# A change to a kernel

A Trainium2 kernel in Tile. Each change is traced through the code before it is run; then its result is given, and at the end why.

## The inputs

From the reference program:

~~~python
D_MODEL = 1024
BATCH = 1
SEQ = 512
DEPTH = 1
GRID_W = 64
HEAD_DIM = 64
A_HEADS = D_MODEL // (2 * HEAD_DIM)
A_KV_HEADS = A_HEADS // 4
A_WINDOW = 128
A_BLOCK = 128
B_HEADS = D_MODEL // (2 * HEAD_DIM)
B_KH_MAX = 8
B_KW = 16
D_FF = 4 * D_MODEL
EPS = 1e-6
A_WIDTH = A_HEADS * HEAD_DIM
A_KV_WIDTH = A_KV_HEADS * HEAD_DIM
B_WIDTH = B_HEADS * HEAD_DIM
IN_WIDTH = A_WIDTH + 2 * A_KV_WIDTH + 3 * B_WIDTH + 2 * D_MODEL
DEPTH_2 = 2
N_Q_HEADS = 8
N_KV_HEADS = 2
GQA_GROUP = N_Q_HEADS // N_KV_HEADS
ATTN_WIDTH = N_Q_HEADS * HEAD_DIM
KV_WIDTH = N_KV_HEADS * HEAD_DIM
N_CONV_GROUPS = 8
CONV_WIDTH = N_CONV_GROUPS * HEAD_DIM
MIX_WIDTH = ATTN_WIDTH + CONV_WIDTH
CONV_K = 3
WINDOW = 128
BLOCK = 128
D_FF_2 = 2816
NORM_EPS = 1e-6
Q_END = ATTN_WIDTH
K_END = Q_END + KV_WIDTH
V_END = K_END + KV_WIDTH
CB_END = V_END + CONV_WIDTH
CC_END = CB_END + CONV_WIDTH
CH_END = CC_END + CONV_WIDTH
IN_WIDTH_2 = CH_END
_drawn_inputs = setup_inputs
def setup_inputs(seed=0):
    out = dict(first_inputs(seed))
    for name, value in second_inputs(seed + 1).items():
        if name != "x":
            out[name + "_2"] = value
    return out
def setup_inputs(seed=0):
    import zlib
    import numpy as np
    out = dict(_drawn_inputs(seed))
    spreads = {}
    factors = {'norm_mix': 5.75,
     'b_gate': 21.407,
     'sink': 8.0,
     'rpb': 4.143,
     'attn_sink_2': 3.43,
     'norm_mlp': 6.297}
    for name, (base, spread) in spreads.items():
        noise = np.random.default_rng([zlib.crc32(name.encode()), seed]).standard_normal(out[name].shape)
        drawn = base * np.exp(spread * noise) if base else spread * noise
        out[name] = __import__('jax').numpy.asarray(drawn.astype(out[name].dtype))
    for name, factor in factors.items():
        out[name] = (out[name] * factor).astype(out[name].dtype)
    return out
~~~

## The kernel

This version passes the check below. Parts that the changes do not touch are left out, as marked.

~~~python
from contextlib import ExitStack
import numpy as np
import concourse.bass as bass
import concourse.tile as tile
from concourse import mybir
from concourse._compat import with_exitstack
F32 = mybir.dt.float32
F32R = mybir.dt.float32r
AF = mybir.ActivationFunctionType
ALU = mybir.AluOpType
PSUM = bass.MemoryType.PSUM
P = 128
S = 512
H = S // 2
D = 1024
KC = D // P
HD = 64
EPS = 1e-6
BIG = 1.0e30
QS = HD ** -0.5
UNIT = 1024
RAW_BUFS = 5
RING = 7
AHEAD = 5
LAG1, LAG2 = 1, 2
MID = 0.5
SLACK = (0.3, 0.2)
STEP = 2
WAIT = (1, 0)
NORM = {"mlp": (8, 10), (0, "ffn1"): (6, 8), (0, "ffn2"): (7, 10), (1, "ffn1"): (7, 10), (1, "ffn2"): (7, 10)}
PLAIN = {"mlp": 1, (0, "ffn1"): 2, (0, "ffn2"): 1, (1, "ffn1"): 1, (1, "ffn2"): 1}
ORDER = [0, 1, 4, 2, 5, 3, 6, 7]
VEC_NAMES = [("norm_mix", 0), ("norm_mlp", 0), ("norm_final", None),
             ("ffn1_norm_2", 0), ("ffn1_norm_2", 1), ("mix_norm_2", 0), ("mix_norm_2", 1),
             ("ffn2_norm_2", 0), ("ffn2_norm_2", 1), ("final_norm_2", None)]
VEC = {v: i for i, v in enumerate(VEC_NAMES)}
V_BG = 8 * len(VEC_NAMES)
V_CV = V_BG + 16
V_N = V_CV + 24
PRODUCTS = (1, 2, 6, 7, 5, 4, 3)
MIX1_HEAD = [("qa", 0), ("ka",), ("va",)]
FILL_AB = [("qa", 1), ("qa", 3), ("ga", 0), ("ga", 1), ("qa", 2), ("ga", 2), ("vb", 0), ("ga", 3), ("ga", 4),
# ... lines 43 to 45 left out
GB_ORDER = []
# ... lines 47 to 50 left out
FILL_C = [("q", 1), ("cc", 0), ("ch", 0), ("q", 2), ("cb", 0), ("cc", 1), ("ch", 1), ("q", 3), ("cc", 3),
          ("cb", 1), ("cc", 2), ("ch", 2), ("cb", 2), ("ch", 3), ("cb", 3)]
def cut(sizes):
    ends = np.cumsum(sizes)
    return [list(range(e - n, e)) for e, n in zip(ends, sizes)]
SLICES1 = cut([4, 4, 6, 6, 6, 6])
SLICES2 = cut([4, 6, 5, 7])
def ffn_order(name, slices, pairs):
    steps = []
    first = pairs(slices[0])
    plain = min(PLAIN[name], len(first) - 1)
    todo = [("R", p, j) for p in first[:plain] for j in range(4)]
    todo += [("P", p, k) for p in first[plain:] for k in PRODUCTS]
    for i, step in enumerate(todo):
        steps += [("norm", h) for h in range(2) if NORM[name][h] == i] + [step]
    for s in range(1, len(slices)):
        ps = pairs(slices[s])
        atoms = [("D", s - 1, n, part) for n in range(KC) for part in range(2)]
        wait = WAIT[slices is SLICES2] if s == 1 else 0
        places, done = 3 * len(ps) - wait, 0
        for i, p in enumerate(ps):
            for j, group in enumerate(((1, 2), (6, 7), (5, 4))):
                steps += [("P", p, k) for k in group]
                upto = len(atoms) * max(0, 3 * i + j + 1 - wait) // places
                steps += atoms[done:upto]
                done = upto
            steps.append(("P", p, 3))
    s = len(slices) - 1
    steps += [("D", s, n, 0) for n in ORDER[:2]]
    for i in range(KC):
        steps += [("D", s, ORDER[i], 1)] + [("D", s, n, 0) for n in ORDER[i + 2:i + 3]]
    return steps
def pairs1(ms):
    return [ms[i] for i in range(0, len(ms), 2)]
def pairs2(ms):
    return list(ms)
def _two_heads(base, c):
    a = np.arange(HD)
    return np.concatenate([base + HD * c + a, base + HD * (c + 4) + a])
def _block(base, c):
    return base + P * c + np.arange(P)
# ... lines 92 to 96 left out
    def tile_(key, arr, layer, r, c, parts=(0, 1)):
        blocks[key] = (arr, layer, r, [c])
        items.extend((key, p) for p in parts)
    for key in MIX1_HEAD + FILL_AB + GB_ORDER:
# ... lines 101 to 110 left out
    def ffn(name, slices, pairs, ups, down, layer):
        for step in ffn_order(name, slices, pairs):
            if step[0] in ("P", "R"):
                key = (name,) + step[:2]
                blocks[key] = (None, layer, rows, ups(step[1]))
                items.append((key, step[2]))
            elif step[0] == "D":
                key = (name, "D", step[1], step[2])
                blocks[key] = (down, layer, np.concatenate([_block(0, k) for k in slices[step[1]]]), [_block(0, step[2])])
                items.append((key, step[3]))
# ... lines 121 to 134 left out
    for key, _ in items:
        if key in where:
            continue
        arr, layer, r, cols = blocks[key]
# ... lines 139 to 151 left out
def pair_unit(unit, blocks):
    return unit[0][0] in ("w_up", "ffn1_wg_2", "ffn1_wu_2", "ffn2_wg_2", "ffn2_wu_2")
def dist_a():
    d = np.abs(np.arange(P)[:, None] + P - np.arange(3 * P)[None, :]).astype(np.float32)
    return np.where(d <= 128, d, BIG).astype(np.float32)
def dist_c():
    d = np.arange(P)[:, None] + P - np.arange(2 * P)[None, :]
    return np.where((d >= 0) & (d < 128), d, BIG).astype(np.float32)
def mask_b():
    out = np.zeros((P, 2, 48), np.float32)
    for v, i in enumerate((0, 3)):
        c = np.arange(16) + 16 * i
        start = np.clip(c - 8, 0, 48)
        ca = np.arange(48) + 16 * (i - 1)
        ok = (ca[None] >= start[:, None]) & (ca[None] < start[:, None] + 16)
        out[:, v] = np.repeat(np.where(ok, 0.0, -BIG).astype(np.float32), 8, axis=0)
    return out.reshape(P, 2 * 48)
@with_exitstack
def two_blocks(ctx, tc, plan, xT, wstream, vecs, sinks, rpb_g, dists, masks, outT):
    nc = tc.nc
    items, blocks, units, where = plan
    cst = ctx.enter_context(tc.tile_pool(name="cst", bufs=1))
    slot_p = ctx.enter_context(tc.tile_pool(name="slot", bufs=1))
    raw_p = ctx.enter_context(tc.tile_pool(name="raw", bufs=RAW_BUFS))
    wt_p = ctx.enter_context(tc.tile_pool(name="wt", bufs=RING))
    ft_p = ctx.enter_context(tc.tile_pool(name="ft", bufs=5))
    at_p = ctx.enter_context(tc.tile_pool(name="at", bufs=3))
    sm_p = ctx.enter_context(tc.tile_pool(name="sm", bufs=3))
    acc_p = ctx.enter_context(tc.tile_pool(name="acc", bufs=3, space=PSUM))
    y_p = ctx.enter_context(tc.tile_pool(name="yp", bufs=1, space=PSUM))
    sp_p = ctx.enter_context(tc.tile_pool(name="sp", bufs=2, space=PSUM))
    ctx.enter_context(tc.manual_schedule())
    xt = cst.tile([P, KC, S], F32, name="xt")
    x = [xt[:, n, :] for n in range(KC)]
    whole, slot = [None] * 52, [None] * 52
    def use_slot(i, dtype):
        whole[i] = slot_p.tile([P, S if i < 50 else 768], dtype, tag=f"r{i}", name=f"r{i}")
        slot[i] = whole[i][:, :S]
        return slot[i]
    for i in range(52):
        use_slot(i, F32R)
    inv = cst.tile([P, S], F32, name="inv")
    inv2 = cst.tile([P, S], F32, name="inv2")
    vec = cst.tile([P, V_N], F32, name="vec")
    ident = cst.tile([P, P], F32, name="ident")
    ones = cst.tile([P, P], F32, name="ones")
    onec = cst.tile([P, 1], F32, name="onec")
    dummy = cst.tile([P, 1], F32, name="dummy")
    epst = cst.tile([P, 1], F32, name="epst")
    dst = cst.tile([P, 640], F32, name="dst")
    msk = cst.tile([P, 2, 48, 1], F32, name="msk")
    snk = cst.tile([P, 3, 8], F32, name="snk")
    nsnk = cst.tile([P, 3, 8], F32, name="nsnk")
    hbg = cst.tile([P, 16], F32, name="hbg")
    gfg = cst.tile([P, KC], F32, name="gfg")
    sqa = inv
    free = list(range(16, 52))
    plain = set()
    def take(n, late=False):
        ids = [i for i in free if i >= 28] if late else list(free)
        got = ids[:n]
        assert len(got) == n, "no free slot"
        for i in got:
            free.remove(i)
        return got
    def give(ids):
        for i in ids:
            if i in plain:
                plain.remove(i)
                use_slot(i, F32R)
        free.extend(ids)
        free.sort()
    def as_f32(i):
        plain.add(i)
        return use_slot(i, F32)
    def pair_of(ids):
        return slot[ids[0]], slot[ids[1]]
    xh = [slot[2 * n] for n in range(KC)]
# ... lines 230 to 234 left out
        lo, hi = slice(0, H), slice(H, S)
# ... lines 236 to 240 left out
    raw, ready, live, sums_of, uses, combined = {}, {}, set(), {}, {}, set()
    for key, _ in items:
        for u, _ in where[key]:
            uses[u] = uses.get(u, 0) + 1
    def load_unit():
        u = st["unit"]
        if u >= len(units):
            return
        st["unit"] += 1
        w = sum(len(b[2]) for b in units[u])
        r = raw_p.tile([P, UNIT], F32, tag="raw", name=f"raw{u}")
        src = wstream[st["off"]: st["off"] + P * w].rearrange("(p f) -> p f", p=P)
        st["off"] += P * w
        nc.sync.dma_start(r[:, :w], src)
        raw[u] = r
    def parts_of(key, part):
        nk = len(blocks[key][2]) // P
        h = nk // 2
        return (0, h) if part == 0 else (h, nk)
# ... lines 260 to 263 left out
        key, part = items[idx]
# ... lines 265 to 273 left out
    def split_item(idx):
        key, part = items[idx]
        combine(idx)
        h = wt_p.tile([P, S], F32R, tag="wh", name=f"wh{idx}")
        lo = wt_p.tile([P, S], F32R, tag="wl", name=f"wl{idx}")
# ... lines 279 to 295 left out
        ready[idx] = (h, lo)
        for u, _ in where[key]:
# ... lines 298 to 307 left out
    def split_to(idx):
        oldest = min(live) if live else st["next"]
        idx = min(idx, oldest + RING - 1, len(items) - 1)
        while st["split"] <= idx:
            split_item(st["split"])
            st["split"] += 1
    def item(key, part, ahead=None):
        idx = st["next"]
        assert items[idx] == (key, part), (items[idx], (key, part))
        live.add(idx)
        split_to(idx + (AHEAD if ahead is None else ahead))
        st["next"] += 1
        return idx
    def done(idx):
        live.discard(idx)
        ready.pop(idx)
    class hid_of:
        def __init__(self, hid, ms):
            self.hid, self.ms = hid, ms
        def __len__(self):
            return len(self.ms)
        def __getitem__(self, k):
            return pair_of(self.hid[self.ms[k]])
    class Tile:
        def __init__(self, key, opnd, pool=None):
            self.key, self.opnd, self.n, self.got = key, opnd, 0, {}
            self.left = [b - a for a, b in (parts_of(key, 0), parts_of(key, 1))]
            pool, tag = pool or (acc_p, "acc")
            name = "_".join(str(k) for k in key).replace("(", "").replace(")", "")
            self.ps = bank(name) if tag == "sp" else pool.tile([P, S], F32, tag=tag, name=name)
        def fetch(self, part):
            self.got[part] = item(self.key, part)
        def mm(self, order):
            for kc in order:
                part = 0 if kc < parts_of(self.key, 0)[1] else 1
                for p in range(part + 1):
                    if p not in self.got:
                        self.fetch(p)
                h, lo = ready[self.got[part]]
                k0, k1 = parts_of(self.key, part)
                c = slice((kc - k0) * P, (kc - k0) * P + P)
                hx, lx = self.opnd[kc]
                self.n += 1
                end = self.n == len(self.opnd)
                nc.tensor.matmul(self.ps, h[:, c], hx, start=(self.n == 1), stop=False)
                nc.tensor.matmul(self.ps, h[:, c], lx, start=False, stop=False)
                nc.tensor.matmul(self.ps, lo[:, c], hx, start=False, stop=end)
                self.left[part] -= 1
                if self.left[part] == 0:
                    done(self.got[part])
        def mm_part(self, part):
            k0, k1 = parts_of(self.key, part)
            self.mm(range(k0, k1))
    deferred, evacs, spaced = [], [], []
    def flush():
        todo, deferred[:] = deferred[:], []
        for f in todo:
            f()
    def evacuate():
        todo, evacs[:] = evacs[:], []
        for _, f in todo:
            f()
    def linear(key, opnd, evac, pool=None, before=None):
        t = Tile(key, opnd, pool)
        t.mm(range(len(opnd)))
        flush()
        if before:
            before()
        evac(t.ps)
    def halves(key, opnd, evac):
        held = {}
        n = len(opnd)
        def step(k):
            def f():
                if k == 0:
                    held["t"] = Tile(key, opnd)
                held["t"].mm(range(k, min(k + STEP, n)))
                if k + STEP >= n:
                    flush()
                    evacuate()
                    evacs.append((key, lambda: evac(held["t"].ps)))
            return f
        return [step(k) for k in range(0, n, STEP)]
    def linear2(keys, opnd, evs, order, late, after=None):
        n_e = len(order) - late
        t0 = Tile(keys[0], opnd)
# ... lines 394 to 418 left out
    def ft(name):
        return ft_p.tile([P, S], F32, tag="ft", name=name)
    def big(tag, name):
        return at_p.tile([P, 768], F32, tag=tag, name=name)
    def split_act(src, hi, lo):
        nc.scalar.copy(hi, src)
        nc.vector.tensor_tensor(lo, src, hi.bitcast(F32), ALU.subtract)
    def bank(name, wide=False):
        t = sp_p.tile([P, 1024], F32, tag="sp", name=name)
        return t if wide else t[:, :512]
    def bank_y(name):
        return y_p.tile([P, 512], F32, tag="y", name=name)
    sums, xg = {}, {}
    sq_slots, late_sums = [], []
    def square_slot():
        sq_slots.extend(take(1, late=True))
        return as_f32(sq_slots[-1])
    def squares(n, acc, key, scale=None, adder=None, apart=KC, alone=False):
        own = ORDER.index(n) >= apart
        sq = square_slot() if own else acc if n == 0 else ft(f"sq{key}{n}")
        if scale is None:
            nc.scalar.activation(sq, x[n], AF.Square)
        else:
            nc.scalar.activation(sq, x[n], AF.Square, scale=scale)
        held = sq_slots[-1:] if own else []
        def total():
            sums[key] = [acc]
            if n:
                (adder or nc.vector).tensor_tensor(acc, acc, sq, ALU.add)
            for i in held:
                sq_slots.remove(i)
                give([i])
        def add():
            if own and alone:
                sums.setdefault(key, []).append(sq)
            elif own:
                late_sums.append(total)
            else:
                total()
        return add
    def prep(n, gcols, adder=None):
        g = gcols[:, n:n + 1]
        nc.scalar.activation(xh[n], x[n], AF.Copy, scale=g)
        add = squares(n, sqa, "a", adder=adder)
        nc.vector.scalar_tensor_tensor(xl[n], x[n], g, xh[n].bitcast(F32), ALU.mult, ALU.subtract)
        add()
    def prep_last(n, gcols):
        add = squares(n, sqa, "a", apart=7, alone=True)
        nc.scalar.activation(x[n], x[n], AF.Copy, scale=gcols[:, n:n + 1])
        add()
    def prep_pairs(n, gcols, second=None):
        g = gcols[:, n:n + 1]
        s = xs[n % 4]["slots"]
        lo, hi = slice(0, H), slice(H, S)
        def square():
            return squares(n, sqa, "a", None if second is None else second[:, n:n + 1], apart=4)
        if n < 4:
            t = big("bias", f"xg{n}")
            d = t[:, 2 * H:]
            xg[n] = t[:, :S]
            nc.scalar.activation(s[0][:, lo], x[n][:, lo], AF.Copy, scale=g)
            nc.vector.tensor_tensor(d, x[n][:, hi], x[n][:, lo], ALU.subtract)
            nc.scalar.activation(s[0][:, hi], d, AF.Copy, scale=g)
            nc.vector.scalar_tensor_tensor(s[1][:, lo], x[n][:, lo], g, s[0][:, lo].bitcast(F32), ALU.mult, ALU.subtract)
            nc.scalar.activation(t[:, lo], d, AF.Copy, scale=g)
            nc.scalar.activation(t[:, hi], x[n][:, hi], AF.Copy, scale=g)
            add = square()
            nc.vector.scalar_tensor_tensor(s[1][:, hi], d, g, s[0][:, hi].bitcast(F32), ALU.mult, ALU.subtract)
        else:
            t = ft(f"t23_{n}")
            u = ft(f"t4_{n}")
            nc.scalar.activation(s[2], x[n], AF.Copy, scale=g)
            nc.vector.scalar_tensor_tensor(t.rearrange("p (a q) -> p a q", a=2), x[n][:, None, hi].to_broadcast([P, 2, H]), g,
                                           xg.pop(n - 4).rearrange("p (a q) -> p a q", a=2), ALU.mult, ALU.subtract)
            nc.scalar.copy(s[4], t)
            nc.vector.scalar_tensor_tensor(u[:, lo], x[n][:, lo], g, t[:, lo], ALU.mult, ALU.subtract)
            nc.vector.scalar_tensor_tensor(s[3], x[n], g, s[2].bitcast(F32), ALU.mult, ALU.subtract)
            nc.scalar.copy(s[6][:, lo], u[:, lo])
            nc.vector.tensor_tensor(s[5], t, s[4].bitcast(F32), ALU.subtract)
            add = square()
            nc.vector.tensor_tensor(s[6][:, hi], u[:, lo], s[6][:, lo].bitcast(F32), ALU.subtract)
        add()
        if second is not None:
            if n == 0:
                xg["f"] = square_slot()
            squares(n, xg["f"], "f", apart=4)()
    def var_of(vp, *keys):
        for m, key in enumerate(keys):
            two = sums.pop(key)
            for i in range(4):
                for j, acc in enumerate(two):
                    nc.tensor.matmul(vp[:, 4 * m + i:4 * m + i + 1], acc[:, P * i:P * i + P], onec,
                                     start=(j == 0), stop=(j == len(two) - 1))
        assert not late_sums
        give(sq_slots)
        sq_slots.clear()
        return vp
    def diagonal(v4):
        dg = ft("dg")
        nc.vector.tensor_tensor(dg.rearrange("p (i t) -> p i t", i=4), ident[:, None, :].to_broadcast([P, 4, P]),
                                v4[:, :, None].to_broadcast([P, 4, P]), ALU.mult)
        return dg
    def spread(dg, sp):
        nc.tensor.matmul(sp, ones, dg, start=True, stop=True)
        return sp
    def make_inv(new_bank=bank, copy=True):
        vp = var_of(new_bank("varp"), "a")
        v4 = sm_p.tile([P, 4], F32, tag="v4", name="v4")
        nc.scalar.activation(v4, vp[:, 0:4], AF.Sqrt, bias=epst)
        nc.vector.reciprocal(v4, v4)
        dg = diagonal(v4)
        def second():
            sp = spread(dg, new_bank("spread"))
            if copy:
                nc.scalar.copy(inv, sp)
            return sp
        return second
    def preload(func):
        nc.scalar.activation(dummy, epst, func)
    def vcols(key):
        o = 8 * VEC[key]
        return vec[:, o:o + 8]
    def make_attention(kind, q, k, v, y, bias_of, sink_idx, band):
        def keys(i):
            return [i + b for b in band if 0 <= i + b < 4]
        state = {}
        def qk(s):
            c, i = divmod(s, 4)
            ks = keys(i)
            n = P * len(ks)
            sp = bank(f"s{kind}{s}", True).rearrange("p (g k) -> p g k", g=2)
            qh, ql = q(c)
            kh, kl = k(c)
            w = max(n, 2 * P)
            sl = slice(P * ks[0], P * ks[0] + w)
            for g in range(2):
                r = slice(HD * g, HD * g + HD)
                qs = slice(P * i, P * i + P)
                for j, (a, b) in enumerate(((qh, kh), (qh, kl), (ql, kh))):
                    nc.tensor.matmul(sp[:, g, :w], a[r, qs], b[r, sl], start=(j == 0), stop=(j == 2))
            bt = bias_of(c, i)
            t = big("t", f"t{kind}{s}").rearrange("p (g k) -> p g k", g=2)
            mx = sm_p.tile([P, 8], F32, tag="mx", name=f"mx{kind}{s}")
# ... lines 562 to 574 left out
        def soft(s):
# ... lines 576 to 578 left out
            den = sm_p.tile([P, 4], F32, tag="den", name=f"den{kind}{s}")
# ... lines 580 to 582 left out
            def rest():
                if sink_idx is not None:
                    nc.vector.tensor_tensor(den[:, 0:2], den[:, 0:2], mx[:, 6:8], ALU.add)
                nc.vector.reciprocal(den[:, 2:4], den[:, 0:2])
                for g in range(2):
                    nc.vector.tensor_scalar(t[:, g, :n], t[:, g, :n], den[:, 2 + g:3 + g], None, ALU.mult)
            return rest
        def tr(s):
            t, mx, n, ks = state[s]
            pp = bank(f"pt{kind}{s}", True)
            pv = pp.rearrange("p (j g q) -> p j g q", g=2, q=P)
            for j in range(len(ks)):
                for g in range(2):
                    nc.tensor.transpose(pv[:, j, g, :], t[:, g, P * j:P * j + P], ident)
            w = 256 * len(ks)
            ids = take(2, late=True) if len(band) == 2 else [50, 51]
            split_act(pp[:, :w], whole[ids[0]][:, :w], whole[ids[1]][:, :w])
            state[s] = ks, ids
# ... lines 601 to 620 left out
        return qk, soft, tr, pv_
    def run_attention(steps, fillers, needs, head=1, late=False):
        n = len(steps)
        lag = LAG2 if late else LAG1
        slots = n + lag + 1
        hold = [] if late else [50, 51]
        assert all(i in free for i in hold)
# ... lines 628 to 631 left out
        def fill():
            if not parts:
                key, c, make = queue.pop(0)
                fs = make()
                parts.extend((key if i == len(fs) - 1 else None, c / len(fs), f) for i, f in enumerate(fs))
            key, c, f = parts.pop(0)
            cost[0] += c
            f()
            have.add(key)
        def fill_to(share, slack):
            while (queue or parts) and cost[0] < total * share - slack:
                fill()
        for _ in range(2 * head):
# ... lines 645 to 669 left out
        give(hold)
    def scaled(ps, name, scale=1.0):
        t = ft(name)
        if scale == 1.0:
            nc.vector.tensor_tensor(t, ps, inv, ALU.mult)
        else:
            nc.vector.scalar_tensor_tensor(t, ps, scale, inv, ALU.mult, ALU.mult)
        return t
    def scaled_by_columns(ps, name, scale=1.0):
        t = ft(name)
        nc.vector.scalar_tensor_tensor(
            t.rearrange("p (c r) -> p r c", r=8), ps.rearrange("p (r c) -> p r c", r=8), scale,
            inv.rearrange("p (r c) -> p r c", r=8), ALU.mult, ALU.mult)
        return t
    def ev_split(ids, scale=1.0, turn=scaled):
        def f(ps):
            split_act(turn(ps, "evs", scale), slot[ids[0]], slot[ids[1]])
        return f
    def ev_v(ids, turn=scaled):
        def f(ps):
            t = turn(ps, "evv")
            def to_tokens():
                vp = bank("vtr")
                for j in range(4):
                    nc.tensor.transpose(vp[:, P * j:P * j + P], t[:, P * j:P * j + P], ident)
                split_act(vp, slot[ids[0]], slot[ids[1]])
            deferred.append(to_tokens)
        return f
    def y_plain(ids, frees, when_done=None):
        def f(c, ip, yp):
            if c not in ids:
                ids[c] = take(2, late=True)
            hi, lo = pair_of(ids[c])
            cs = slice(256 * ip, 256 * ip + 256)
            for g in range(2):
                r = slice(HD * g, HD * g + HD)
                src = yp[r, :, g, :]
                nc.scalar.copy(hi[r, cs].rearrange("p (a q) -> p a q", a=2), src)
                nc.vector.tensor_tensor(lo[r, cs].rearrange("p (a q) -> p a q", a=2), src,
                                        hi[r, cs].rearrange("p (a q) -> p a q", a=2).bitcast(F32), ALU.subtract)
            if ip == 1:
                give(frees(c))
                if c == 3 and when_done is not None:
                    when_done.append(True)
        return f
    def ev_res(n, scale, prepare):
        def f(ps):
            nc.vector.scalar_tensor_tensor(x[n], ps, scale, x[n], ALU.mult, ALU.add)
            if prepare:
                prepare(n)
        return f
# ... lines 721 to 728 left out
    for _ in range(RAW_BUFS - 2):
# ... lines 730 to 754 left out
    def ev_ga(n):
        def f(ps):
            nc.scalar.activation(mg[n], scaled(ps, "evg"), AF.Tanh, scale=0.5, bias=hbg[:, n:n + 1])
        return f
    def ev_pa(n):
        def f(ps):
            nc.vector.scalar_tensor_tensor(mg[n], mg[n], 1.0, ps, ALU.add, ALU.mult)
        return f
    gbt = {}
    def ev_gb(n):
        def f(ps):
            gbt[n] = t = scaled(ps, f"gb{n}")
            nc.scalar.activation(t, t, AF.Tanh, scale=0.5, bias=hbg[:, 8 + n:9 + n])
        return f
# ... lines 769 to 784 left out
    def alibi(kind, d0, w):
        def f(c, i):
            if (kind, c) not in bias_cache:
                bt = big("bias", f"al{kind}{c}").rearrange("p (g k) -> p g k", g=2)
                for g in range(2):
                    nc.vector.tensor_scalar(bt[:, g, :w], dst[:, d0:d0 + w], -(2.0 ** -(c + 4 * g + 1)), None, ALU.mult)
                bias_cache[(kind, c)] = bt
            bt = bias_cache[(kind, c)]
            return bt[:, :, P:] if i == 0 else bt
        return f
    def ids_pair(ids):
        return lambda c: pair_of(ids[c])
    def rpb_load(c, v):
        bt = big("bias", f"bb{c}{v}").rearrange("p (g k) -> p g k", g=2)
        nc.gpsimd.dma_start(bt, rpb_g[c, v % 2].rearrange("p (g n) -> p g n", g=2))
        bias_cache[(c, v)] = bt
# ... lines 801 to 805 left out
        lo, hi = (P, 384) if i == 0 else (0, 256) if i == 3 else (0, 384)
# ... lines 807 to 820 left out
    def needs_ab(s):
        c = s % 16 // 4
        if s < 16:
            return [("qa", c)] if c else []
        return [("qb", c), ("kb", c), ("vb", c)]
# ... lines 826 to 828 left out
    give([i for c in range(4) for i in ya[c]])
    mo = [take(2, late=True) for _ in range(KC)]
    def ev_pb(n):
        def f(ps):
            t = gbt.pop(n)
            nc.vector.scalar_tensor_tensor(
                t.rearrange("p (r c) -> p r c", r=8), t.rearrange("p (r c) -> p r c", r=8), 1.0,
                ps.rearrange("p (c r) -> p r c", r=8), ALU.add, ALU.mult)
            nc.vector.tensor_tensor(t, mg[n], t, ALU.add)
            nc.gpsimd.dma_start(x[n], xv[:, n, :])
            split_act(t, slot[mo[n][0]], slot[mo[n][1]])
        return f
    for key in GB_ORDER:
# ... lines 842 to 845 left out
    give([i for c in range(4) for i in yb[c]])
    LAST_POOL = {ORDER[-2]: (y_p, "y"), ORDER[-1]: (sp_p, "sp")}
    def out_linear(prefix, op, order, scale, prepare, before):
        linear2([prefix + ("wo", n) for n in ORDER[:2]], op, [ev_res(n, scale, prepare) for n in ORDER[:2]], order, 1)
        for n in ORDER[2:]:
            linear(prefix + ("wo", n), op, ev_res(n, scale, prepare), LAST_POOL.get(n), before if n == ORDER[-1] else None)
        preload(AF.Sqrt)
    A_OF = {1: "b11", 2: "b21", 6: "t2", 7: "t3", 5: "t1", 4: "t4", 3: "b22"}
    def feed_forward(name, slices, pairs, start, finish, scale, prepare):
        held, tiles, hid = {"plain": []}, {}, {}
        norm, later = {}, []
        lo, hi = slice(0, H), slice(H, S)
        def product(m, p):
            key = (name, "P", m)
            if p == 1:
                held[m] = {"X": acc_p.tile([P, S], F32, tag="acc", name=f"X{m}"), "g": ft(f"g{m}"), "u": ft(f"u{m}")}
# ... lines 862 to 867 left out
            for k in range(4):
# ... lines 869 to 874 left out
                nc.tensor.matmul(out, l[:, c], hx, start=False, stop=(k == 3), skip_group_check=skip)
            done(idx)
            g, u = d["g"], d["u"]
            if p == 1:
                nc.scalar.copy(g[:, lo], out)
            elif p == 2:
                nc.vector.tensor_tensor(g[:, lo], out, g[:, lo], ALU.add)
            elif p == 6:
                nc.scalar.copy(u[:, lo], out)
            elif p == 7:
                nc.scalar.copy(u[:, hi], out)
            elif p == 5:
                nc.scalar.copy(g[:, hi], out)
                nc.vector.tensor_tensor(u[:, hi], u[:, hi], g[:, hi], ALU.add)
            elif p == 4:
                nc.vector.tensor_tensor(u[:, lo], out, u[:, lo], ALU.add)
            else:
                later.extend(finish(m, g, u, out, hid))
                held.pop(m)
        def plain(m, j):
            key = (name, "R", m)
            if j == 0:
                held[m] = []
                for i in range(2):
                    ids = take(1, late=True)
                    held[m].append((acc_p.tile([P, S], F32, tag="acc", name=f"R{m}_{i}"), as_f32(ids[0]), ids))
                held["plain"].append(m)
            ps, t, _ = held[m][j % 2]
            idx = item(key, j, 0)
            h, l = ready[idx]
            for k in range(4):
                s = xs[k]["slots"][2 * (j // 2):]
                c = slice(P * k, P * k + P)
                first, skip = j < 2 and k == 0, j >= 2
                nc.tensor.matmul(ps, h[:, c], s[0], start=first, stop=False, skip_group_check=skip)
                nc.tensor.matmul(ps, h[:, c], s[1], start=False, stop=False, skip_group_check=skip)
                nc.tensor.matmul(ps, l[:, c], s[0], start=False, stop=(k == 3), skip_group_check=skip)
            done(idx)
            if j < 2:
                nc.scalar.copy(t[:, hi], ps[:, lo])
            else:
                nc.scalar.copy(t[:, lo], ps[:, lo])
                nc.vector.tensor_tensor(t[:, hi], ps[:, hi], t[:, hi], ALU.add)
        def plain_end(m):
            (_, t0, i0), (_, t1, i1) = held.pop(m)
            later.extend(finish(m, t0, t1, None, hid))
            later.append(lambda: give(i0 + i1))
        def down(s, n, part, before):
            assert not spaced
            last = s == len(slices) - 1
            while not set(slices[s] if part else slices[s][:len(slices[s]) // 2]) <= set(hid):
                later.pop(0)()
            if part == 0:
                pool = (LAST_POOL.get(n) if before else None) if last else None if n % 2 else (y_p, "y")
                tiles[n] = Tile((name, "D", s, n), hid_of(hid, slices[s]), pool)
            tiles[n].mm_part(part)
            if part == 1:
                if last and n == 0:
                    preload(AF.Sqrt)
                if last and n == KC - 1 and before:
                    before()
                ev_res(n, scale, prepare if last else None)(tiles.pop(n).ps)
                if n == KC - 1:
                    for m in slices[s]:
                        give(hid.pop(m))
        def first():
            plain(pairs(slices[0])[0], 0)
        def rest(before=None):
            for step in ffn_order(name, slices, pairs)[1:]:
                if step[0] == "P":
                    todo = later[:1]
                    del later[:1]
                    product(*step[1:])
                    for f in todo:
                        f()
                    split_to(st["next"] - 1 + AHEAD)
                    flush()
                    if spaced:
                        spaced.pop(0)()
                elif step[0] == "R":
                    plain(*step[1:])
                    for _ in range(-(-len(late_sums) // (4 - step[2]))) if len(late_sums) else ():
                        late_sums.pop(0)()
                    split_to(st["next"] - 1 + AHEAD)
                elif step[0] == "D":
                    down(*step[1:], before)
                    if later:
                        later.pop(0)()
                elif step[1] == 0:
                    norm["second"] = start()
                else:
                    norm["second"]()
                    for m in held["plain"]:
                        plain_end(m)
        return first, rest
    def finish_relu(m, g, u, c12, hid):
        lo, hi = slice(0, H), slice(H, S)
        if c12 is None:
            nc.vector.scalar_tensor_tensor(g, g, 0.0, inv, ALU.max, ALU.mult)
        else:
            nc.vector.scalar_tensor_tensor(g[:, hi], c12, 0.0, inv[:, hi], ALU.max, ALU.mult)
            nc.vector.scalar_tensor_tensor(g[:, lo], g[:, lo], 0.0, inv[:, lo], ALU.max, ALU.mult)
        nc.vector.scalar_tensor_tensor(u, u, 0.0, inv, ALU.max, ALU.mult)
        nc.scalar.activation(g, g, AF.Square)
        nc.scalar.activation(u, u, AF.Square)
        def split(k, t):
            hid[k] = take(2, late=True)
            split_act(t, *pair_of(hid[k]))
        return [lambda: split(m, g), lambda: split(m + 1, u)]
    def finish_silu(m, g, u, c12, hid):
        lo, hi = slice(0, H), slice(H, S)
        if c12 is None:
            nc.vector.tensor_tensor(g, g, inv, ALU.mult)
        else:
            nc.vector.tensor_tensor(g[:, hi], c12, inv[:, hi], ALU.mult)
            nc.vector.tensor_tensor(g[:, lo], g[:, lo], inv[:, lo], ALU.mult)
        nc.vector.tensor_tensor(u, u, inv, ALU.mult)
        def split():
            hid[m] = take(2, late=True)
            split_act(u, *pair_of(hid[m]))
        return [lambda: nc.scalar.activation(g, g, AF.Silu), lambda: nc.vector.tensor_tensor(u, u, g, ALU.mult), split]
    gf = vcols(("norm_final", None))
    def boundary_inv():
        vp = var_of(bank_y("varp"), "a", "f")
        v4 = sm_p.tile([P, 4], F32, tag="v4", name="v4")
        f4 = sm_p.tile([P, 4], F32, tag="f4", name="f4")
# ... lines 1001 to 1004 left out
        dg = diagonal(v4)
        nc.scalar.activation(f4, vp[:, 4:8], AF.Sqrt, bias=epst)
        def second():
            nc.scalar.copy(inv, spread(dg, bank_y("spread")))
            nc.vector.reciprocal(f4, f4)
            dg2 = diagonal(f4)
            def residual():
                invf = big("bias", "invf")[:, :S]
                nc.scalar.copy(invf, spread(dg2, bank_y("invf")))
                def times(n):
                    return lambda: nc.vector.scalar_tensor_tensor(x[n], x[n], gf[:, n:n + 1], invf, ALU.mult, ALU.mult)
                spaced.extend(times(n) for n in range(KC))
            deferred.append(residual)
        return second
    def mix2(l, before):
        qs, ys, tmp = {0: take(2)}, {}, {}
        ks, vs = take(2), take(2)
        linear2([(l,) + k for k in MIX2_HEAD], xop, [ev_split(qs[0], QS), ev_split(ks), ev_v(vs)], ar, 1, make_inv)
        cs = [take(2, late=True) for _ in range(4)]
        nc.vector.tensor_tensor(inv2, inv, inv, ALU.mult)
        def tap(j, c):
            o = V_CV + 12 * l + 4 * j + c
            return vec[:, o:o + 1]
        def ev_conv(kind, c):
            def f(ps):
                if kind == "cc":
                    tmp["cc", c] = u = ft("cc")
                    nc.vector.tensor_tensor(u, ps, inv2, ALU.mult)
                elif kind == "ch":
                    u = tmp.pop(("cc", c))
                    nc.vector.tensor_tensor(u, u, ps, ALU.mult)
                    tmp["y", c] = yv = ft("cy")
                    nc.scalar.activation(yv, u, AF.Copy, scale=tap(2, c))
                    nc.vector.scalar_tensor_tensor(yv[:, 1:], u[:, :S - 1], tap(1, c), yv[:, 1:], ALU.mult, ALU.add)
                    nc.vector.scalar_tensor_tensor(yv[:, 2:], u[:, :S - 2], tap(0, c), yv[:, 2:], ALU.mult, ALU.add)
                else:
                    b = scaled(ps, "cb")
                    nc.vector.tensor_tensor(b, b, tmp.pop(("y", c)), ALU.mult)
                    split_act(b, *pair_of(cs[c]))
            return f
        def fl(key):
            def make():
                if key[0] == "q":
                    qs[key[1]] = take(2)
                    return halves((l,) + key, xop, ev_split(qs[key[1]], QS))
                return halves((l,) + key, xop, ev_conv(*key))
            return (key, 1.0, make)
        f_c = make_attention(f"c{l}", ids_pair(qs), lambda c: pair_of(ks), lambda c: pair_of(vs),
                             y_plain(ys, lambda c: qs[c] + (ks + vs if c == 3 else [])),
                             alibi(f"c{l}", 384, 256), 1 + l, (-1, 0))
        run_attention([(*f_c, s) for s in range(16)], [fl(k) for k in FILL_C],
                      lambda s: [("q", s // 4)] if s >= 4 else [], late=True)
        both = [ys[c] for c in range(4)] + cs
        out_linear((l,), [pair_of(i) for i in both], [4, 5, 6, 7, 0, 1, 2, 3], 1.0,
                   lambda n: prep_pairs(n, vcols(("ffn2_norm_2", l))), before)
        for i in both:
            give(i)
    mlp = feed_forward("mlp", SLICES1, pairs1, lambda: make_inv(bank_y), finish_relu, 1.0,
                       lambda n: prep_pairs(n, gfg, gf))
    out_linear((), [pair_of(i) for i in mo], ar, 0.5, lambda n: prep_pairs(n, vcols(("norm_mlp", 0))), mlp[0])
    for i in mo:
        give(i)
    rest = mlp[1]
    for l in range(2):
        ffn1 = feed_forward((l, "ffn1"), SLICES2, pairs2, (lambda: make_inv(bank_y)) if l else boundary_inv, finish_silu,
                            0.5, lambda n: prep(n, vcols(("mix_norm_2", l))))
        ffn2 = feed_forward((l, "ffn2"), SLICES2, pairs2, lambda: make_inv(bank_y), finish_silu, 0.5,
                            (lambda n: prep_last(n, vcols(("final_norm_2", None)))) if l else
                            (lambda n: prep_pairs(n, vcols(("ffn1_norm_2", 1)))))
        rest(ffn1[0])
        ffn1[1]()
        mix2(l, ffn2[0])
        rest = ffn2[1]
    rest()
    last = make_inv(copy=False)()
    for n in range(KC):
        nc.vector.tensor_tensor(x[n], x[n], last, ALU.mult)
        (nc.sync if n % 2 else nc.scalar).dma_start(outT[P * n:P * n + P, :], x[n])
    assert st["next"] == len(items)
def kernel(**inputs):
    import concourse.bacc as _bacc
    from concourse.bass_utils import run_bass_kernel_spmd as _run
    inp = {k: np.asarray(v) for k, v in inputs.items()}
    plan = weight_plan()
    units = plan[2]
    stream = np.empty(sum(P * len(b[2]) for u in units for b in u), np.float32)
    off = 0
    for u in units:
        w = sum(len(b[2]) for b in u)
        block = stream[off:off + P * w].reshape(P, w)
        off += P * w
        o = 0
        for name, layer, rows, cols in u:
            n = len(rows)
            sub = inp[name][layer][rows][:, cols]
            block[:, o:o + n] = sub.reshape(n // P, P, P).transpose(1, 0, 2).reshape(P, n)
            o += n
    vecs = np.empty((P, V_N), np.float32)
    for (name, layer), i in VEC.items():
        v = inp[name] if layer is None else inp[name][layer]
        vecs[:, 8 * i:8 * i + 8] = v.reshape(8, P).T
    vecs[:, V_BG:V_BG + 16] = inp["b_gate"][0].reshape(16, P).T
    vecs[:, V_CV:] = inp["conv_w_2"].reshape(24, P).T
    sinks = np.stack([inp["sink"][0], inp["attn_sink_2"][0], inp["attn_sink_2"][1]])
    pad = np.full((8, 2, 15, 64), -BIG, np.float32)
    pad[:, 0, :, 16:47] = inp["rpb"][0]
    pad[:, 1, :, 23:39] = inp["rpb"][0][:, :, 7:23]
    rows = np.stack([pad[:, :, 7 - r:15 - r, :].transpose(0, 1, 3, 2).reshape(8, 2, 512) for r in range(8)], axis=2)
    rpb_g = np.stack([rows[..., 8 * (15 - c):8 * (15 - c) + 384] for c in range(16)], axis=2)
    rpb_g = rpb_g.reshape(4, 2, 2, P, 384).transpose(0, 2, 3, 1, 4).reshape(4, 2, P, 768)
    arrays = {
        "in_x": np.ascontiguousarray(inp["x"][0].T),
        "in_w": stream,
        "in_vec": vecs,
        "in_sink": np.ascontiguousarray(sinks),
        "in_rpb": np.ascontiguousarray(rpb_g),
        "in_dist": np.concatenate([dist_a(), dist_c()], axis=1),
        "in_mask": mask_b(),
    }
    nc = _bacc.Bacc("TRN2", target_bir_lowering=False, num_devices=1)
    args = [nc.dram_tensor(n, a.shape, mybir.dt.from_np(a.dtype), kind="ExternalInput").ap() for n, a in arrays.items()]
    out = nc.dram_tensor("out", (D, S), F32, kind="ExternalOutput").ap()
    with tile.TileContext(nc) as tc:
        two_blocks(tc, plan, *args, out)
    r = _run(nc, [arrays], core_ids=[0])
    return np.ascontiguousarray(r.results[0]["out"].T)[None]
~~~

## The check

Each version is built for the chip and then run in the instruction-level simulator with its race detector on. The run must end, and the outputs must be finite and agree with the reference within bounds. A version can fail by a data race, a semaphore race, a deadlock, NaN or inf, wrong values, a read of memory that it has not written, or a refusal by the build. The simulator fills memory that was never written with NaN and refuses most reads of bytes that still belong to an earlier tile. Tile gives a tile its slot at its first write; tiles of one tag take their slots in the order in which the code first writes them, while other ready work may be reordered; a deadlock over slots is found when the kernel is built.

## Change 1, to the kernel above

~~~diff
--- before.py
+++ after.py
@@ -30,6 +30,7 @@
 NORM = {"mlp": (8, 10), (0, "ffn1"): (6, 8), (0, "ffn2"): (7, 10), (1, "ffn1"): (7, 10), (1, "ffn2"): (7, 10)}
 PLAIN = {"mlp": 1, (0, "ffn1"): 2, (0, "ffn2"): 1, (1, "ffn1"): 1, (1, "ffn2"): 1}
 ORDER = [0, 1, 4, 2, 5, 3, 6, 7]
+LAST, HALVED = (1, "ffn2"), 4
 VEC_NAMES = [("norm_mix", 0), ("norm_mlp", 0), ("norm_final", None),
              ("ffn1_norm_2", 0), ("ffn1_norm_2", 1), ("mix_norm_2", 0), ("mix_norm_2", 1),
              ("ffn2_norm_2", 0), ("ffn2_norm_2", 1), ("final_norm_2", None)]
@@ -59,7 +60,7 @@
     steps = []
     first = pairs(slices[0])
     plain = min(PLAIN[name], len(first) - 1)
-    todo = [("R", p, j) for p in first[:plain] for j in range(4)]
+    todo = [("R", p, j) for j0 in (0, 2) for p in first[:plain] for j in (j0, j0 + 1)]
     todo += [("P", p, k) for p in first[plain:] for k in PRODUCTS]
     for i, step in enumerate(todo):
         steps += [("norm", h) for h in range(2) if NORM[name][h] == i] + [step]
@@ -77,9 +78,10 @@
             steps.append(("P", p, 3))
     s = len(slices) - 1
     steps += [("D", s, n, 0) for n in ORDER[:2]]
-    for i in range(KC):
-        steps += [("D", s, ORDER[i], 1)] + [("D", s, n, 0) for n in ORDER[i + 2:i + 3]]
-    return steps
+    turns = [(("D", s, ORDER[i], 1), [("D", s, n, 0) for n in ORDER[i + 2:i + 3]]) for i in range(KC)]
+    for i, (end, begin) in enumerate(turns):
+        steps += begin if name == LAST and i >= KC - HALVED else [end] + begin
+    return steps + ([end for end, _ in turns[KC - HALVED:]] if name == LAST else [])
 def pairs1(ms):
     return [ms[i] for i in range(0, len(ms), 2)]
 def pairs2(ms):
@@ -358,6 +360,18 @@
         def mm_part(self, part):
             k0, k1 = parts_of(self.key, part)
             self.mm(range(k0, k1))
+        def mm_tokens(self, part, cols):
+            if part not in self.got:
+                self.fetch(part)
+            h, lo = ready[self.got[part]]
+            k0, k1 = parts_of(self.key, part)
+            for kc in range(k0, k1):
+                c = slice((kc - k0) * P, (kc - k0) * P + P)
+                hx, lx = self.opnd[kc]
+                ps = self.ps[:, cols]
+                nc.tensor.matmul(ps, h[:, c], hx[:, cols], start=False, stop=False, skip_group_check=True)
+                nc.tensor.matmul(ps, h[:, c], lx[:, cols], start=False, stop=False, skip_group_check=True)
+                nc.tensor.matmul(ps, lo[:, c], hx[:, cols], start=False, stop=(kc == k1 - 1), skip_group_check=True)
     deferred, evacs, spaced = [], [], []
     def flush():
         todo, deferred[:] = deferred[:], []
@@ -463,7 +477,7 @@
         nc.vector.scalar_tensor_tensor(xl[n], x[n], g, xh[n].bitcast(F32), ALU.mult, ALU.subtract)
         add()
     def prep_last(n, gcols):
-        add = squares(n, sqa, "a", apart=7, alone=True)
+        add = squares(n, sqa, "a")
         nc.scalar.activation(x[n], x[n], AF.Copy, scale=gcols[:, n:n + 1])
         add()
     def prep_pairs(n, gcols, second=None):
@@ -521,7 +535,7 @@
     def spread(dg, sp):
         nc.tensor.matmul(sp, ones, dg, start=True, stop=True)
         return sp
-    def make_inv(new_bank=bank, copy=True):
+    def make_inv(new_bank=bank):
         vp = var_of(new_bank("varp"), "a")
         v4 = sm_p.tile([P, 4], F32, tag="v4", name="v4")
         nc.scalar.activation(v4, vp[:, 0:4], AF.Sqrt, bias=epst)
@@ -529,9 +543,7 @@
         dg = diagonal(v4)
         def second():
             sp = spread(dg, new_bank("spread"))
-            if copy:
-                nc.scalar.copy(inv, sp)
-            return sp
+            nc.scalar.copy(inv, sp)
         return second
     def preload(func):
         nc.scalar.activation(dummy, epst, func)
@@ -897,7 +909,8 @@
                 held[m] = []
                 for i in range(2):
                     ids = take(1, late=True)
-                    held[m].append((acc_p.tile([P, S], F32, tag="acc", name=f"R{m}_{i}"), as_f32(ids[0]), ids))
+                    ps = bank(f"R{m}_{i}") if i and held["plain"] else acc_p.tile([P, S], F32, tag="acc", name=f"R{m}_{i}")
+                    held[m].append((ps, as_f32(ids[0]), ids))
                 held["plain"].append(m)
             ps, t, _ = held[m][j % 2]
             idx = item(key, j, 0)
@@ -927,6 +940,10 @@
             if part == 0:
                 pool = (LAST_POOL.get(n) if before else None) if last else None if n % 2 else (y_p, "y")
                 tiles[n] = Tile((name, "D", s, n), hid_of(hid, slices[s]), pool)
+            if last and name == LAST and part == 1 and n in ORDER[KC - HALVED:]:
+                if n == ORDER[-1]:
+                    finale(tiles)
+                return
             tiles[n].mm_part(part)
             if part == 1:
                 if last and n == 0:
@@ -937,6 +954,55 @@
                 if n == KC - 1:
                     for m in slices[s]:
                         give(hid.pop(m))
+        def finale(tiles):
+            gcols = vcols(("final_norm_2", None))
+            ends = ORDER[KC - HALVED:]
+            own = take(1, late=True)
+            sq_end = as_f32(own[0])
+            roots = {}
+            def output(n, cols):
+                tiles[n].mm_tokens(1, cols)
+                nc.vector.scalar_tensor_tensor(x[n][:, cols], tiles[n].ps[:, cols], scale, x[n][:, cols], ALU.mult, ALU.add)
+                sq = sq_end if n == ends[-1] else ft(f"sqe{n}")
+                nc.scalar.activation(sq[:, cols], x[n][:, cols], AF.Square)
+                nc.scalar.activation(x[n][:, cols], x[n][:, cols], AF.Copy, scale=gcols[:, n:n + 1])
+                if n != ends[-1]:
+                    nc.vector.tensor_tensor(sqa[:, cols], sqa[:, cols], sq[:, cols], ALU.add)
+            def root(h):
+                vp = bank(f"varp{h}")
+                for i in range(2):
+                    t = slice(H * h + P * i, H * h + P * i + P)
+                    for j, acc in enumerate((sqa, sq_end)):
+                        nc.tensor.matmul(vp[:, i:i + 1], acc[:, t], onec, start=(j == 0), stop=(j == 1))
+                v2 = sm_p.tile([P, 4], F32, tag="v4", name="v2")[:, :2]
+                nc.scalar.activation(v2, vp[:, 0:2], AF.Sqrt, bias=epst)
+                nc.vector.reciprocal(v2, v2)
+                dg = ft("dg")[:, :H]
+                nc.vector.tensor_tensor(dg.rearrange("p (i t) -> p i t", i=2), ident[:, None, :].to_broadcast([P, 2, P]),
+                                        v2[:, :, None].to_broadcast([P, 2, P]), ALU.mult)
+                roots[h] = dg
+            def stores(h, sp, ns):
+                cols = slice(H * h, H * h + H)
+                for n in ns:
+                    nc.vector.tensor_tensor(x[n][:, cols], x[n][:, cols], sp, ALU.mult)
+                    (nc.sync if n % 2 else nc.scalar).dma_start(outT[P * n:P * n + P, cols], x[n][:, cols])
+            lo, hi = slice(0, H), slice(H, S)
+            for n in ends:
+                output(n, lo)
+            for n in ends[:2]:
+                output(n, hi)
+            root(0)
+            output(ends[2], hi)
+            sp = spread(roots[0], bank("spread0")[:, :H])
+            stores(0, sp, range(3))
+            output(ends[3], hi)
+            stores(0, sp, range(3, KC))
+            root(1)
+            sp = spread(roots[1], bank_y("spread1")[:, :H])
+            stores(1, sp, range(KC))
+            give(own)
+            for n in ends:
+                tiles.pop(n)
         def first():
             plain(pairs(slices[0])[0], 0)
         def rest(before=None):
@@ -949,7 +1015,7 @@
                         f()
                     split_to(st["next"] - 1 + AHEAD)
                     flush()
-                    if spaced:
+                    if spaced and step[2] in (2, 7, 4, 3):
                         spaced.pop(0)()
                 elif step[0] == "R":
                     plain(*step[1:])
@@ -1076,10 +1142,6 @@
         mix2(l, ffn2[0])
         rest = ffn2[1]
     rest()
-    last = make_inv(copy=False)()
-    for n in range(KC):
-        nc.vector.tensor_tensor(x[n], x[n], last, ALU.mult)
-        (nc.sync if n % 2 else nc.scalar).dma_start(outT[P * n:P * n + P, :], x[n])
     assert st["next"] == len(items)
 def kernel(**inputs):
     import concourse.bacc as _bacc
~~~

### Trace

1. Hunks in order.
 - `LAST, HALVED`: new constants.
 - `todo`: the `R` steps of two plain pairs are interleaved, which matters only for `(0, "ffn1")`.
 - End of `ffn_order`: for `(1, "ffn2")`, the last four part-1 steps move to the end.
 - `mm_tokens`: column-sliced matmuls into a `Tile`'s PSUM, with `start=False`.
 - `prep_last`: `apart=7, alone=True` is dropped, so its squares add into `sqa`.
 - `make_inv`: `copy` is dropped; it always writes `inv`.
 - `plain`: the second pair's `R{m}_1` moves from tag `acc` to tag `sp`.
 - `down`: skips part 1 of the four end tiles and calls `finale` at the last.
 - `finale`: tags `sp`, `y`, `ft` and `v4`, one late slot, `sqa`, `x`, `outT`.
 - `spaced`: popped only after products 2, 7, 4, 3.
 - The tail after `rest()` is removed.

2. Interleaved `R` order. With two pairs a and b, `todo` starts a0 a1 b0 b1 a2 a3 b2 b3. `feed_forward` iterates the same `ffn_order`, and the printed part of the weight plan's `ffn` does so too, so `items[idx] == (key, part)` holds for these steps. The `NORM` entry (6, 8) places the start after a3 and the second after b3. Are all `late_sums` drained before `var_of` asserts `not late_sums`? At a3, j=3 makes the divisor 1, so every remaining entry pops; that is index 5, before the norm at 6. Closed.

3. PSUM for those four tiles. Pair a takes two `acc` slots. For pair b, `held["plain"]` is non-empty, so i=0 takes the third `acc` slot and i=1 takes `bank(...)`, one of two `sp` slots. `make_inv` and `boundary_inv` use `bank_y` here, so they do not contend. `X` of the first product needs an `acc` slot, and pair a's last readers are the copies and adds at j=2 and 3, already issued. Closed. Each `j<2` group's first matmul has `start=True` on the low half, and `j>=2` writes with `start=False`.

4. Late slots: four by b1, beside up to nine square slots, from the 24 ids at 28 or above when the preceding hid lists have been given back. That leaves room. `square_slot` contents are read before `give`.

5. `prep_last` with default `apart=KC=8`: `own` is never true, so n=0 writes `sqa` by `Square` and n=1, 4, 2 add to it. `sq_slots` gains nothing. `sums["a"]` stays unread, harmlessly. `sqa = inv`: is `inv` still needed? Its last readers are the `finish_silu` calls of this feed-forward, and all hidden parts must be in `hid` before the last slice's `down` passes its `while`. Closed.

6. End of the step list for `(1, "ffn2")`. `ORDER = [0,1,4,2,5,3,6,7]`, s = 3. First D part 0 of n=0 and n=1. Turns:
 - i=0: end 0, begin 4.
 - i=1: end 1, begin 2.
 - i=2: end 4, begin 5.
 - i=3: end 2, begin 3.
 - i=4 (end of 5 withheld): begin 6.
 - i=5 (end of 3 withheld): begin 7.
 - i=6, 7: nothing.
 - Then the ends of 5, 3, 6, 7.
 So after n=2 ends, tiles 5, 3, 6 and 7 are all open with part 0 written and part 1 pending.

7. Which PSUM pool holds these four? The line is `pool = (LAST_POOL.get(n) if before else None) if last else None if n % 2 else (y_p, "y")`. Here `last` is true, so the value is `LAST_POOL.get(n) if before else None`. `before` is the argument of `rest`; the final call is plain `rest()`, with `rest = ffn2[1]` for l=1, so `before` is None. The pool is None for every n, and `Tile.__init__` takes `pool or (acc_p, "acc")`. `LAST_POOL`, which would put 6 in `y` and 7 in `sp`, is not reached. `acc_p` has `bufs=3`.

8. Slots by hand. In the old order: 0,1 open; after end 0, 4 opens; at most two or three held. In the new order: 0→a, 1→b, 4→c, then 2 reuses 0's slot, 5 reuses 1's, 3 reuses 4's, 6 reuses 2's (its `ev_res` was issued at i=3). Now 5, 3 and 6 fill all three slots. Tile 7's first write is the `start=True` matmul of its part 0, issued at i=5. It needs the slot of 5, the oldest, to be released.

9. When does 5 release? A release depends on all accessors of the tile. Those of 5 include `output(5, lo)` and `output(5, hi)` in `finale`: `mm_tokens` matmuls on TensorE, then the VectorE add. `finale` runs only at the step `("D", 3, 7, 1)`, after the part-0 matmuls of 7. Could the scheduler lift 5's part 1 over 7's part 0? The context enters `tc.manual_schedule()`, so the code's order stands; the Trainium skill's TensorE page also has matmuls start and complete in program order, only weight loads being pulled ahead. Thus 7's first matmul waits for matmuls behind it in the same queue. The wait has no exit, and 3 and 6 are no better, since each also ends in `finale`.

10. Remaining `finale` places, briefly. `mm_tokens` fetches part 1 in order 5, 3, 6, 7, which matches the items; four live weight items fit `RING = 7`, and `done` is not called, which only bounds look-ahead at the stream's end. Its `start=False` matmuls add onto bits set by part 0. `sq_end` is written for both halves by `output(7, lo)` and `output(7, hi)`: `root(0)` reads columns below 256 after `output(7, lo)`, and `root(1)` reads the rest after `output(7, hi)`. `bank_y("spread1")` finds `y` free in this slice. `v2` and `dg` are fully written before use. GpSimd touches no PSUM here. `stores` covers both halves of all eight x tiles, so removing the tail loses no output.

11. `spaced`: four pops per product group instead of seven, and `down` asserts it empty. Eight entries need two pairs' pops before the first D step of `(0, "ffn1")`. `SLICES2[0]` has four entries, two plain and two products pairs, giving about eight pops at k = 2, 7, 4, 3 twice, less those before `residual` runs; the following slice's first pair adds some before its first D atom. The norm's second at index 8 precedes the first product, so `residual` is flushed in product 1, before the pop at 2. Eight pops, eight entries: it empties exactly.

12. Weighing. The fault met first is that of steps 7 to 9: four accumulators open over three `acc` slots, with the release of the oldest behind the waiting matmul on its own queue. It holds on every schedule that keeps code order, and the build looks for such cycles. Nothing else found fails. The forecast is a deadlock over slots.

Verdict before the run: it deadlocks (chance of passing: 5 in 100).

### Result

The version deadlocked.

~~~text
DeadlockException: Deadlock detected!
Tile 1, 'ffn2'_D_3_7_26845 (needed by I-26846, InstMatmult from kernel.py::354) is waiting for a slot of tag 'acc' of pool 'acc' (bufs=3); all of that tag's slots are held by 1, 'ffn2'_D_3_3_26817, 1, 'ffn2'_D_3_5_26782, 1, 'ffn2'_D_3_6_26831.
If the tiles on a line above must be live at the same time, raise bufs= for their tag or give some of them another tag.
  line 1189, in kernel: with tile.TileContext(nc) as tc:
~~~

## Trying a fix

Steps 7 to 9 found this fault: tile D_3_7, needed by matmul I-26846, finds D_3_5, D_3_3 and D_3_6 in all three `acc` slots until `finale`. Tile 7 needs another tag; `y` suits it because `spread1` is first written after `output(ends[3], hi)`.

~~~diff
--- before.py
+++ after.py
@@ -940,4 +940,6 @@
             if part == 0:
                 pool = (LAST_POOL.get(n) if before else None) if last else None if n % 2 else (y_p, "y")
+                if last and name == LAST and n == ORDER[-1]:
+                    pool = (y_p, "y")
                 tiles[n] = Tile((name, "D", s, n), hid_of(hid, slices[s]), pool)
             if last and name == LAST and part == 1 and n in ORDER[KC - HALVED:]:
~~~

Tiles 5, 3 and 6 keep the three `acc` slots and 7 takes the single `y` slot, idle since tile 6 of slice 2. `spread1` waits only for the add of `output(ends[3], hi)`, issued earlier. `varp0`, `spread0` and `varp1` still share two `sp` slots, and PSUM does not grow. The remaining risk is a second fault in `finale`, chiefly its column writes into groups that part 0 left without a stop. Chance of passing: 84 in 100.

The patched version stopped with an error in the simulator.

~~~text
RuntimeError: Attempt to read from psum tensor 1, 'ffn2'_D_3_5_26782 but that data is in the middle of an accumulation group. 
~~~

### A second try, on top of the first

The first try cured its fault: the build passes and another fault that the deadlock hid shows in the simulator. `output(5, lo)` reads 'ffn2'_D_3_5, and the message puts that data in the middle of an accumulation group. In `mm`, the group starts at `self.n == 1` and stops at `self.n == len(self.opnd)`, 7 for `SLICES2[3]`. Part 0 covers `7 // 2` = 3 operands, so no stop is set; part 1 now goes through `mm_tokens`, added by the change, whose stops carry `skip_group_check=True` and evidently leave the group open. The group must be stopped by the last part-0 matmul. `plain` shows the accepted form: a full-width group stopped at `k == 3`, then additions with the check skipped. Tiles 3, 6 and 7 have the same slip, so all four ends are mended.

~~~diff
--- before.py
+++ after.py
@@ -334,4 +334,5 @@
         def __init__(self, key, opnd, pool=None):
             self.key, self.opnd, self.n, self.got = key, opnd, 0, {}
+            self.last = len(opnd)
             self.left = [b - a for a, b in (parts_of(key, 0), parts_of(key, 1))]
             pool, tag = pool or (acc_p, "acc")
@@ -351,5 +352,5 @@
                 hx, lx = self.opnd[kc]
                 self.n += 1
-                end = self.n == len(self.opnd)
+                end = self.n == self.last
                 nc.tensor.matmul(self.ps, h[:, c], hx, start=(self.n == 1), stop=False)
                 nc.tensor.matmul(self.ps, h[:, c], lx, start=False, stop=False)
@@ -943,4 +944,6 @@
                     pool = (y_p, "y")
                 tiles[n] = Tile((name, "D", s, n), hid_of(hid, slices[s]), pool)
+                if last and name == LAST and n in ORDER[KC - HALVED:]:
+                    tiles[n].last = parts_of(tiles[n].key, 0)[1]
             if last and name == LAST and part == 1 and n in ORDER[KC - HALVED:]:
                 if n == ORDER[-1]:
~~~

With `last` = 3, the third part-0 operand closes the group of each end tile, and `mm_tokens` then adds with `start=False` onto written bits, as `plain` does for `j >= 2`. Every other tile keeps its stop at `len(opnd)`, and no slot or byte is added. The risk left is that additions to half of the columns count differently from the full-width ones in `plain`, or that a later place in `finale` fails; both look modest. Chance of passing: 86 in 100.

The patched version passed the check.

The run confirms that the first try's `y` slot and the early stop together pass the check; the patched version was not run on a chip. The `y` line cures the slot cycle, as the changed message already showed. `last` only places a stop marker, with the same sums. Nothing of the change is given up: `spread1` already follows tile 7 through `root(1)`. Tile 6 could take `y` instead.

## Why change 1 failed

The deciding rule for the deadlock comes from the code and the first message: no more accumulators may be open at a first write than their tag has slots, when the releases stand behind that write in the same queue. Before the change the last slice began with two tiles, and each later one began only after an earlier one had ended, so at most two of that slice were open, and the `acc` default was harmless.

The second rule comes from the simulator's message: it refuses a read of PSUM data whose accumulation group it still holds open. Before the change `mm` counted every operand and set the stop itself. `mm_tokens` bypasses that count, and its own stops, set with `skip_group_check=True`, did not close the group. For this fault the second patch only quiets the check: the sums are the same with and without the stop, and the Trainium skill's PSUM page has the last-matmul flag without observable effect on trn2 hardware.

On a chip. The build stops while the instructions are being ordered, so no program exists and nothing reaches a chip.

The trace in hindsight. One clause of step 3 is false: it puts the `start=True` of each `j<2` group on the low half, while `plain` passes the whole `ps` to `nc.tensor.matmul(ps, h[:, c], s[0], start=first, ...)`, so the start covers all 512 columns. Step 5 is loose: the `while` in `down` asks for every hidden part only at part 1, and for the first half at part 0. Neither touches the verdict.

Steps 7 to 9 decided it and hold. Step 10 looked at the right lines, checked the written bits and missed that the group opened by part 0 no longer gets its stop from `mm` in part 1; step 12's "Nothing else found fails" rests on that gap. The deadlock hid this second fault, and the first try's run exposed it.

Step 2 leans on `weight_plan`, step 3 on `product` and step 11 on `boundary_inv`, each partly left out. The deadlock settled only the slot cycle. The second pair's `sp` bank, the late slots, the rest of `finale` and the thinned `spaced` pops were tested together when the patched version passed.

To carry over. When a change postpones the finishing steps of several accumulators, count how many are open at the next first write against `bufs` of the pool each really gets, following the default that applies in that call. Then check that each group is still closed, by a stop that the check counts, before it is read.
